# A change to a kernel

A Trainium2 kernel in raw Bass. Each change is traced through the code before it is run; then its result is given, and at the end why.

## The inputs

From the reference program:

~~~python
D_MODEL = 1024
BATCH = 1
SEQ = 128
DEPTH = 2
DEC_BATCH = 1
DEC_SEQ = 256
PAST_LEN = 128
GRID_W = 64
GROUP_W = D_MODEL // 4
HEAD_DIM = 64
MIX_W = 4 * GROUP_W
CONV_W = GROUP_W
MLA_HEADS = GROUP_W // HEAD_DIM
MLA_NOPE = HEAD_DIM
MLA_ROPE = HEAD_DIM // 2
MLA_V = HEAD_DIM
Q_LORA = D_MODEL // 4
KV_LORA = D_MODEL // 8
RET_HEADS = GROUP_W // HEAD_DIM
RET_DK = HEAD_DIM
RET_DV = HEAD_DIM
RET_CHUNK = 64
POOL_WINDOWS = (2, 4, 8, 16)
POOL_GROUPS = 4
POOL_CH = GROUP_W // POOL_GROUPS
PEER_HEADS = 8
PEER_N_KEYS = 128
PEER_EXPERTS = PEER_N_KEYS * PEER_N_KEYS
PEER_TOPK = 16
PEER_QDIM = 128
PEER_HALF = PEER_QDIM // 2
ROPE_BASE = 10000.0
AXIS_PAIRS = MLA_ROPE // 4
Q_BLOCK = 128
TOKEN_BLOCK = 128
EPS = 1e-6
OFF_MLA = 3 * CONV_W
OFF_RET = OFF_MLA + Q_LORA + KV_LORA + MLA_ROPE
OFF_POOL = OFF_RET + 4 * GROUP_W
IN_COLS = OFF_POOL + GROUP_W
kernel_name = 'hybrid_diffusion_prefix_step'
~~~

The reference program's inputs, by name, type and shape:

~~~text
x_prompt: float32 [1, 128, 1024]
x_sample: float32 [1, 256, 1024]
cache_mla_ckv: float32 [1, 2, 128, 128]
cache_mla_krope: float32 [1, 2, 128, 32]
state_ret: float32 [1, 2, 2, 4, 64, 64]
c: float32 [1, 1024]
c_ctx: float32 [1024]
w_mod: float32 [2, 1024, 6144]
b_mod: float32 [2, 6144]
norm1: float32 [2, 1024]
norm2: float32 [2, 1024]
w_in: float32 [2, 1024, 2464]
conv_w: float32 [2, 3, 256]
mla_q_norm: float32 [2, 256]
mla_w_uq: float32 [2, 256, 4, 96]
mla_kv_norm: float32 [2, 128]
mla_w_uk: float32 [2, 128, 4, 64]
mla_w_uv: float32 [2, 128, 4, 64]
ret_decay_logit: float32 [2, 2, 4]
pool_w: float32 [2, 4, 64, 64]
pool_scale: float32 [2, 256]
w_out: float32 [2, 1024, 1024]
peer_w_q: float32 [2, 1024, 1024]
peer_subkeys: float32 [2, 8, 2, 128, 64]
peer_u: float32 [2, 16384, 1024]
peer_v: float32 [2, 16384, 1024]
norm_f: float32 [1024]
~~~

## The kernel

This version passes the check below. Parts that the changes do not touch are left out, as marked.

~~~python
from contextlib import ExitStack
import numpy as np
import concourse.bass as bass
from concourse import mybir
F32 = mybir.dt.float32
U32 = mybir.dt.uint32
ALU = mybir.AluOpType
ACT = mybir.ActivationFunctionType
AX = mybir.AxisListType.X
P = 128
D = 1024
DC = D // P
DEPTH = 2
SEQ = 128
DEC = 256
PAST = 128
GROUP_W = D // 4
HD = 64
HEADS = GROUP_W // HD
ROPE = HD // 2
QK = HD + ROPE
Q_LORA = D // 4
KV_LORA = D // 8
GRID_W = 64
WINDOWS = (2, 4, 8, 16)
EPS = 1e-6
SM_SCALE = float(QK) ** -0.5
K_SCALE = float(HD) ** -0.5
OFF_MLA = 3 * GROUP_W
OFF_RET = OFF_MLA + Q_LORA + KV_LORA + ROPE
OFF_POOL = OFF_RET + 4 * GROUP_W
LAT = Q_LORA + KV_LORA + ROPE
PEER_H = 8
N_KEYS = 128
EXPERTS = N_KEYS * N_KEYS
TOPK = 16
PICKS = PEER_H * TOPK
LOWEST = -3.0e38
# ... lines 39 to 61 stand in the diff
    kind, *a = stage
    if kind == "start":
        return [(1, [("vec",)])]
    if kind == "modrow":
        return [(7, [("modrow", *a)])]
    if kind == "modcol":
        return [(1, [("modcol", *a)])]
    if kind == "modscale":
        return [(1, [])]
    if kind == "keys":
        return [(2, [("sk", a[0], b) for b in range(2)])]
    if kind == "decay":
        return [(6, [])]
    if kind == "ln":
        got = [(4, []), (3, [("xnT", *a, b) for b in range(2)])]
        return got + ([(3, [("h2tok", a[1], b) for b in range(2)])] if a[0] == 2 else [])
# ... lines 78 to 84 stand in the diff
    ts, nt = TILES[m], len(TILES[m])
    if kind == "in":
        got = [(6, [("zm", t)]) for t in ts] + [(1.7 * nt, [("a", m, f)]) for f in range(6)]
        got += [(3.4, [("zp", t)]) for t in ts] + [(1.7 * nt, [("rqk", m, f)]) for f in range(4)]
        got += [(3.4, [("rk", m)])] if STREAM[m] == 0 else []
        return got + [(7, [("rvg", t)]) for t in ts]
    if kind == "mla":
        got = [(3, [])] * nt
        got += [(2, ([("ctxT", m)] if STREAM[m] and t == ts[0] else []) + [("latT", t)]) for t in ts]
        for t in ts:
            got += [(3, [("q", t)]), (2, [("qT", t)])]
        got += [(4, [("kT", m, h) for h in range(HEADS)]), (2, [("v", m, k) for k in range(nk_of(m))])]
        for t in ts:
            got += [(5, [("sc", t, h) for h in range(HEADS)]), (4, [])]
            got += [(2, [("pT", t, 2 * p), ("pT", t, 2 * p + 1), ("o", t, p)]) for p in range(2)]
        return got
    if kind == "conv":
        return [(4, [])]
    if kind == "ret":
        got = [(1, [("inn", m, 0, i) for i in range(nt)])]
        for h in range(HEADS):
            got.append((2, [("inn", m, h + 1, i) for i in range(nt) if h + 1 < HEADS] + [("oh", m, h)]))
        got += [(1, []), (2, [("st", m)])] if STREAM[m] == 0 else []
        for t in ts:
            got += [(2, []), (1, [("yrT", t)])]
        return got
    if kind == "pool":
        return [(3, [("pl", m, b) for b in range(2)]), (2, [("plo", m, b) for b in range(2)])]
    if kind == "out":
        return [(4, [("gate", 1, m, b) for b in range(2)])] + [(8, [("mix", t, b)]) for b in range(2) for t in ts]
    assert kind == "q"
    return [(1.7 * nt, [("qp", m, h)]) for h in range(PEER_H)]
def weight_blocks(stage):
    kind, *a = stage
    if kind == "modrow":
        yield ("w_mod", a[0], [(512 * a[1], 512)], ("modrow", *a))
    elif kind == "in":
        m = a[0]
        last = TILES[m][-1]
# ... lines 124 to 134 left out
def announced(stage):
    kind, *a = stage
    if kind == "start":
        yield from [("cond", 0), ("abs_logit", 0), ("log1p", 0), ("decay_log", 0)]
# ... lines 139 to 191 left out
    elif kind == "pool":
        for p in range(2):
            yield ("pooled", (a[0], p))
            yield ("y_pool", (a[0], p))
    elif kind == "out":
        yield from (("gate", (1, a[0], b)) for b in range(2))
        yield from (("mixed", t) for t in TILES[a[0]])
    elif kind == "q":
        yield from (("qp", (a[0], h)) for h in range(PEER_H))
    elif kind == "score":
        yield from (("scores", (a[0], b)) for b in range(4))
    elif kind == "topk":
        yield from [("gate_arg", a[0]), ("gate_exp", a[0]), ("picked", a[0])]
    elif kind == "finish":
        yield from (("gate", (2, a[0], b)) for b in range(2))
        yield ("updated", a[0])
        if a[0] >= 3:
            yield ("sumsq", ("final", a[0]))
            yield ("std", ("final", a[0]))
            yield ("final", a[0])
def mod_stages(l, js):
    return [(kind, l, j) for j in js for kind in ("modrow", "modcol")]
def mixers(m):
    return [("mla", m), ("conv", m), ("ret", m), ("pool", m)]
def choose(t):
    return [("score", t), ("topk", t)]
def schedule():
    def beats_of(stages):
        return [(w, (stage, i)) for stage in stages for i, (w, _) in enumerate(beats(stage))]
    def side_by_side(stages, others):
        main, side = beats_of(stages), beats_of(others)
        total, n, at, got = sum(w for w, _ in main), len(side), 0, []
        for w, beat in main:
            got.append(beat)
            at += w
            while side and n - len(side) < n * at / total:
                got.append(side.pop(0)[1])
        return got + [beat for _, beat in side]
# ... lines 230 to 244 stand in the diff
    order += side_by_side(mixers(0), mod_stages(0, range(4, 10)) + [("modscale", 0, 2)])
    order += [beat for _, beat in beats_of([("out", 0), ("ln", 2, 0), ("q", 0)] + choose(0))]
    order += along(0, [("ln", 1, 1), ("ln", 1, 2), ("in", 1)] + mixers(1) + [("out", 1), ("ln", 2, 1), ("ln", 2, 2), ("q", 1)]
                   + choose(1) + mod_stages(0, range(10, 12)))
    order += along(1, [("finish", 0)] + choose(2) + mod_stages(1, range(12))
                   + [("modscale", 1, 1), ("modscale", 1, 2), ("keys", 1), ("decay", 1)])
    order += along(2, [("finish", 1), ("ln", 1, 3), ("in", 2)] + mixers(2) + [("out", 2), ("ln", 2, 3), ("q", 2)] + choose(3))
    order += along(3, [("finish", 2), ("ln", 1, 4), ("ln", 1, 5), ("in", 3)] + mixers(3)
                   + [("out", 3), ("ln", 2, 4), ("ln", 2, 5), ("q", 3)] + choose(4))
    order += along(4, [("finish", 3)] + choose(5))
# ... lines 255 to 260 stand in the diff
    bank, blocks, value, total, before = {}, [], {}, {}, {}
    n, last_gate = 0, None
    for what, i, *_ in order:
        if what == "groups":
            continue
        for key in beats(what)[i][1]:
            bank[key] = (n % ring, n // ring)
            n += 1
        if i == 0:
            blocks += list(weight_blocks(what))
            for name, key in announced(what):
                total[name] = total.get(name, 0) + 1
                value[name, key] = total[name]
            if what[0] in ("out", "finish"):
                before[what] = last_gate
                last_gate = what
    blocks.sort(key=lambda b: bank[b[3]][1] * ring + bank[b[3]][0])
    return ring, order, bank, blocks, value, total, before
def hybrid_step(nc, a, c, outs):
    y_prompt, y_sample, new_ckv, new_krope, new_state = outs
    RING, ORDER, BANK, BLOCKS, VALUE, TOTAL, GATE_BEFORE = plan()
    WSLOTS = 2
    block_at = {}
    for n, (what, layer, cols, last) in enumerate(BLOCKS):
        block_at[what, layer, last] = n
    landed_at, per_slot = [], [0] * WSLOTS
    for n, (_, _, cols, _) in enumerate(BLOCKS):
        per_slot[n % WSLOTS] += 16 * len(cols)
        landed_at.append(per_slot[n % WSLOTS])
    with ExitStack() as ctx:
        def sb(name, shape, dt=F32):
            return ctx.enter_context(nc.sbuf_tensor(name, shape, dt))
        def sem(name):
            return ctx.enter_context(nc.semaphore(name))
        ident = sb("ident", [P, P])
        iota16 = sb("iota16", [P, TOPK])
        pos3 = sb("pos3", [P, 2, 3])
        cs = sb("cs", [P, 2, 2, ROPE])
        band = sb("band", [P, 3, 4, P])
# ... lines 300 to 306 stand in the diff
        w_ukv = sb("w_ukv", [P, 2, GROUP_W])
        w_pool = sb("w_pool", [P, 2, HD])
        s0 = sb("s0", [P, 2, 2 * HD])
        ctx_ckv = sb("ctx_ckv", [P, KV_LORA])
        ctx_kr = sb("ctx_kr", [P, ROPE])
        normf = sb("normf", [P, D])
        skT = sb("skT", [P, PEER_H, N_KEYS])
        modc = sb("modc", [P, DEPTH, 48, 2])
        moda = sb("moda", [P, DEPTH, 2, 2, DC])
        decay = sb("decay", [P, HEADS, 3 * P])
        dcol = sb("dcol", [P, 2, HEADS, 3])
        x = sb("x", [P, 3, D])
        h2 = sb("h2", [P, 3, D])
        hT = sb("hT", [P, DC, DEC])
        yT = hT
        xn = sb("xn", [P, D])
        gate_row = sb("gate_row", [P, D])
        wring = sb("wring", [P, WSLOTS, DC, 512])
        mrow = sb("mrow", [2, 2, 512])
        za = sb("za", [P, 6, DEC])
        rqk = sb("rqk", [P, 4, DEC])
        zm = sb("zm", [P, 2, LAT])
        zp = sb("zp", [P, 2, GROUP_W])
        rv = sb("rv", [P, 2, 2, GROUP_W])
        scratch = sb("scratch", [P, 6144])
        at = [0]
        def part(n):
            at[0] += n
            return scratch[:, at[0] - n:at[0]]
        lat = part(2 * 384).rearrange("p (i n) -> p i n", i=2)
        q_tok = part(384)
        qlT = part(512).rearrange("p (k n) -> p k n", k=2)
        ckvT = part(384)
        qT = part(1024).rearrange("p (h n) -> p h n", h=4)
        kT = part(4 * 384).rearrange("p (h n) -> p h n", h=4)
        vtok = part(768).rearrange("p (k n) -> p k n", k=3)
        pooled = part(512).rearrange("p (b n) -> p b n", b=2)
        rk = part(256)
        assert at[0] <= 6144, at[0]
        at[0] = 0
        s_sb = part(2048)
        cand = part(2048)
        tv = part(256).rearrange("p (n k) -> p n k", k=TOPK)
        ti = part(256).bitcast(U32).rearrange("p (n k) -> p n k", k=TOPK)
        tif = part(256).rearrange("p (n k) -> p n k", k=TOPK)
        cv = part(128).rearrange("p (n k) -> p n k", k=TOPK)
        sel = part(128).bitcast(U32).rearrange("p (n k) -> p n k", k=TOPK)
        sel2 = part(256).bitcast(U32).rearrange("p (q n) -> p q n", q=2)
        self_ = part(256).rearrange("p (q n) -> p q n", q=2)
        e12 = part(256).rearrange("p (q n) -> p q n", q=2)
        assert at[0] <= 6144, at[0]
# ... lines 358 to 368 left out
        eidx = sb("eidx", [P, 2, PICKS], U32)
        gates = sb("gates", [P, 2, PICKS])
        ubuf = sb("ubuf", [P, SLOTS, D])
        vbuf = sb("vbuf", [P, SLOTS, D])
        dot = sb("dot", [P, G])
        act_dot = sb("act_dot", [P, G])
        coef = sb("coef", [P, 2, G])
        diag = sb("diag", [P, DIAGS, P])
# ... lines 377 to 436 left out
        dve_done = sem("dve_done")
# ... lines 438 to 455 left out
        def beat_of(i, stage, running, body, *args):
            if i == 0:
                running[stage] = body(*args)
            if running[stage] is None:
                assert len(beats(stage)) == 1, stage
            else:
                assert next(running[stage], "over") is None, stage
                if i == len(beats(stage)) - 1:
                    assert next(running[stage], "over") == "over", stage
# ... lines 465 to 468 left out
        SMALL.append((ident[:, :], c["ident"]))
        SMALL.append((iota16[:, :], c["iota16"].partition_broadcast(P)))
        SMALL.append((pos3[:, :, :], c["pos3"]))
        SMALL.append((cs[:, :, :, :], c["rope"]))
        SMALL.append((band[:, :, :, :], c["band"]))
        SMALL.append((edge[:, :, :, :], c["edge"]))
        SMALL.append((logit[:, 0, :], a["ret_decay_logit"].rearrange("l r h -> (l r h)").partition_broadcast(P)))
        SMALL.append((normf[:, :], a["norm_f"].partition_broadcast(P)))
        N_SMALL = len(SMALL)
        def layer_loads(l):
# ... lines 479 to 483 left out
            for g in range(2):
                half = slice(HD * g, HD * g + HD)
                loads.append((w_pool[half, :, :], a["pool_w"][l, g:4:2].rearrange("q i o -> i q o")))
                for r in range(2):
                    loads.append((s0[half, :, HD * r:HD * r + HD], a["state_ret"][0, l, r, g:4:2].rearrange("q k v -> k q v")))
# ... lines 489 to 500 left out
        def _(sp):
            for r0, n, src in ROWS:
                sp.dma_start(vec_rows[r0:r0 + n, 0, :], src).then_inc(rows_landed, 16)
            sp.dma_start(vec_rows[0:96, 1, :], a["b_mod"].rearrange("l (k p) -> (l k) p", p=P)).then_inc(rows_landed, 16)
            def weight(n):
                what, layer, cc, last = BLOCKS[n]
# ... lines 507 to 509 left out
                for c0, w in cc:
                    sp.dma_start(wring[:, n % WSLOTS, :, off:off + w],
                                 a[what][layer].rearrange("(k p) n -> p k n", p=P)[:, :, c0:c0 + w])\
                      .then_inc(w_landed[n % WSLOTS], 16)
                    off += w
            for dst, src in SMALL[:1]:
                sp.dma_start(dst, src).then_inc(small_landed, 16)
            for n in range(WSLOTS):
                weight(n)
            for dst, src in SMALL[1:]:
                sp.dma_start(dst, src).then_inc(small_landed, 16)
# ... lines 521 to 523 left out
            def layer_constants(l):
                for dst, src in layer_loads(l):
                    sp.dma_start(dst, src).then_inc(layer_landed, 16)
# ... lines 527 to 530 left out
            for stage, i, *_ in ORDER:
                if stage == "groups" or i:
# ... lines 533 to 537 left out
                for what, layer, _, last in weight_blocks(stage):
                    while n <= block_at[what, layer, last]:
# ... lines 540 to 542 left out
        def _(pe):
            def weights(what, layer, last):
                n = block_at[what, layer, last]
                pe.wait_ge(w_landed[n % WSLOTS], landed_at[n])
                return wring[:, n % WSLOTS, :, :]
            def start(_):
# ... lines 549 to 554 left out
                pe.wait_ge(cond_ready, nth("cond", 0))
            def modrow(l, j):
# ... lines 557 to 560 left out
                for k in range(DC):
                    mm = pe.matmul(ps[0:2, :], cond[:, :, k], w[:, k, :], start=(k == 0), stop=(k == DC - 1))
# ... lines 563 to 581 left out
            def ln(which, t):
                i, cc = tok(M_OF[t], t)
# ... lines 584 to 603 left out
            def project(m):
# ... lines 605 to 607 left out
                def by_token(key, t, w, c0, n):
                    _, cc = tok(m, t)
                    pe.wait_ge(bank_free[slot(*key)], use(*key))
                    ps = psum[slot(*key)]
                    for k in range(DC):
                        mm = pe.matmul(ps[:, 0:n], hT[:, k, cc], w[:, k, c0:c0 + n], start=(k == 0), stop=(k == DC - 1))
                    mm.then_inc(bank_filled[slot(*key)], 1)
                def by_feature(key, w, c0):
                    pe.wait_ge(bank_free[slot(*key)], use(*key))
                    ps = psum[slot(*key)]
                    for k in range(DC):
                        mm = pe.matmul(ps[:, 0:T], w[:, k, c0:c0 + P], hT[:, k, 0:T], start=(k == 0), stop=(k == DC - 1))
# ... lines 620 to 648 left out
            def mla(m):
# ... lines 650 to 702 left out
                for t in TILES[m]:
                    _, cc = tok(m, t)
# ... lines 705 to 730 left out
            def ret(m):
# ... lines 732 to 773 left out
                for t in TILES[m]:
                    i, _ = tok(m, t)
# ... lines 776 to 822 left out
            def out(m):
# ... lines 824 to 827 left out
                for b in range(2):
                    w = weights("w_out", LAYER[m], ("mix", TILES[m][-1], b))
                    for t in TILES[m]:
                        _, cc = tok(m, t)
# ... lines 832 to 835 left out
                        for k in range(DC):
                            mm = pe.matmul(ps[:, :], yT[:, k, cc], w[:, k, :], start=(k == 0), stop=(k == DC - 1))
                        mm.then_inc(bank_filled[slot("mix", t, b)], 1)
                        yield
            def query(m):
# ... lines 841 to 843 left out
                for b in range(2):
                    w = weights("peer_w_q", LAYER[m], ("qp", m, 4 * b + 3))
                    for i in range(4):
# ... lines 847 to 849 left out
                        for k in range(DC):
                            mm = pe.matmul(ps[:, 0:T], w[:, k, P * i:P * i + P], hT[:, k, 0:T], start=(k == 0), stop=(k == DC - 1))
                        mm.then_inc(bank_filled[slot(*key)], 1)
                        yield
            def score(t):
                m = M_OF[t]
                _, cc = tok(m, t)
# ... lines 857 to 865 left out
            def finish(t):
                gate(2, t, LAYER[M_OF[t]], STREAM[M_OF[t]])
# ... lines 868 to 870 left out
            def groups(t, lo, hi):
                def group(i, first, last):
                    rows = [r for r in range(G) if not on_vector(PICKS * t + G * i + r)]
                    for r in rows:
                        n = tensor_rows(PICKS * t + G * i + r)
                        pe.wait_ge(v_landed[r], 16 * (NG * t + i + 1))
                        pe.wait_ge(diag_built, n)
                        for b in range(2):
                            mm = pe.matmul(ysum[:, b, :], diag[:, (n - 1) % DIAGS, :], vbuf[:, r, 512 * b:512 * b + 512],
# ... lines 880 to 887 left out
                if hi == NG:
                    group(NG - 1, False, True)
            running = {}
            for stage, i, *more in ORDER:
                if stage == "groups":
                    groups(i, *more)
# ... lines 894 to 919 left out
                elif kind == "finish":
                    beat_of(i, stage, running, finish, *n)
        @block.scalar
        def _(act):
            def std(key, *parts):
                act.wait_ge(sumsq_ready, nth("sumsq", key))
                for dst, src, n in parts:
                    ins = act.activation(dst, src, ACT.Sqrt, scale=1.0 / n, bias=EPS)
                ins.then_inc(std_ready, 1)
            def start(_):
                act.wait_ge(small_landed, 16 * N_SMALL)
                act.wait_ge(bank_filled[slot("vec")], use("vec"))
                act.activation(cols[:, :], psum[slot("vec")][:, 0:VC + 96], ACT.Copy)\
                   .then_inc(bank_free[slot("vec")], 1)
                act.wait_ge(bank_free[slot("vec")], use("vec") + 1)
                act.activation(cond[:, :, :], cols[:, 0:16].rearrange("p (s k) -> p s k", s=2), ACT.Silu).then_inc(cond_ready, 1)
                act.wait_ge(cond_ready, nth("cond", 0))
# ... lines 937 to 965 left out
            def ln(which, t):
                m = M_OF[t]
                l, s = LAYER[m], STREAM[m]
                _, cc = tok(m, t)
# ... lines 970 to 994 left out
            def project(m):
# ... lines 996 to 1008 left out
                for t in TILES[m]:
                    i, _ = tok(m, t)
# ... lines 1011 to 1026 left out
                for t in TILES[m]:
                    i, _ = tok(m, t)
# ... lines 1029 to 1035 left out
            def mla(m):
# ... lines 1037 to 1047 left out
                for t in TILES[m]:
# ... lines 1049 to 1055 left out
                    for k in range(2):
                        act.activation(qlT[:, k, cc], ps[:, P * k:P * k + P], ACT.Identity,
                                       scale=cols[:, QNORM + 2 * l + k:QNORM + 2 * l + k + 1])
# ... lines 1059 to 1063 left out
                for t in TILES[m]:
                    _, cc = tok(m, t)
# ... lines 1066 to 1086 left out
                for t in TILES[m]:
                    _, cc = tok(m, t)
# ... lines 1089 to 1114 left out
            def ret(m):
# ... lines 1116 to 1129 left out
                for t in TILES[m]:
                    _, cc = tok(m, t)
# ... lines 1132 to 1141 left out
            def pool_(m):
# ... lines 1143 to 1151 left out
                for b in range(2):
                    act.wait_ge(bank_filled[slot("plo", m, b)], use("plo", m, b))
                    act.activation(yT[:, 6 + b, 0:T], psum[slot("plo", m, b)][:, 0:T], ACT.Identity, scale=cols[:, POOLS + 2 * l + b:POOLS + 2 * l + b + 1])\
                       .then_inc(bank_free[slot("plo", m, b)], 1)
                    act.wait_ge(bank_free[slot("plo", m, b)], use("plo", m, b) + 1)
                    act.sem_inc(y_pool_ready, 1)
                yield
            def gate(which, n):
                kind, last = GATE_BEFORE["out" if which == 1 else "finish", n] or (None, None)
                if kind == "out":
                    act.wait_ge(mixed_ready, nth("mixed", TILES[last][-1]))
                elif kind == "finish":
                    act.wait_ge(updated_ready, nth("updated", last))
                for b in range(2):
                    act.wait_ge(bank_filled[slot("gate", which, n, b)], use("gate", which, n, b))
                    act.activation(gate_row[:, 512 * b:512 * b + 512], psum[slot("gate", which, n, b)][:, 0:512], ACT.Copy)\
                       .then_inc(bank_free[slot("gate", which, n, b)], 1)
                    act.wait_ge(bank_free[slot("gate", which, n, b)], use("gate", which, n, b) + 1)
                    act.sem_inc(gate_ready, 1)
            def out(m):
                gate(1, m)
                yield
                for t in TILES[m]:
                    yield
                    yield
            def query(m):
                T = P * len(TILES[m])
                for h in range(PEER_H):
                    act.wait_ge(bank_filled[slot("qp", m, h)], use("qp", m, h))
                    act.activation(qpT[:, h, 0:T], psum[slot("qp", m, h)][:, 0:T], ACT.Copy)\
                       .then_inc(bank_free[slot("qp", m, h)], 1)
                    act.wait_ge(bank_free[slot("qp", m, h)], use("qp", m, h) + 1)
                    act.sem_inc(qp_ready, 1)
                    yield
            def score(t):
                if t:
                    act.wait_ge(picked_ready, nth("picked", t - 1))
                if STREAM[M_OF[t]] == 0:
                    act.wait_ge(cache_stored, 32 * (LAYER[M_OF[t]] + 1))
                for b in range(4):
                    act.wait_ge(bank_filled[slot("s", t, b)], use("s", t, b))
                    act.activation(s_sb[:, 512 * b:512 * b + 512], psum[slot("s", t, b)][:, 0:512], ACT.Copy)\
                       .then_inc(bank_free[slot("s", t, b)], 1)
# ... lines 1195 to 1205 stand in the diff
                yield
                if t >= 3:
                    std(("final", t), (stat[:, 1:2], stat[:, 0:1], D))
                    act.wait_ge(final_ready, nth("final", t))
                    dst = y_prompt[0] if t == 3 else y_sample[0, P * (t - 4):P * (t - 4) + P, :]
                    act.dma_start(dst, xn[:, :]).then_inc(y_stored, 16)
                    yield
            def groups(t, lo, hi):
                def group(i):
                    act.wait_ge(u_free, PICKS * t + G * i + G)
                    act.activation(act_dot[:, :], dot[:, :], ACT.Gelu_apprx_tanh).then_inc(gelu_done, 1)
                    for r in range(G):
                        if r == 0:
                            act.wait_ge(coef_done, i + (NG * t + 1))
                        if on_vector(PICKS * t + G * i + r):
                            continue
                        n = tensor_rows(PICKS * t + G * i + r)
                        if n > DIAGS:
                            act.wait_ge(v_free, n - DIAGS)
                        act.activation(diag[:, (n - 1) % DIAGS, :], ident[:, :], ACT.Copy, scale=coef[:, i % 2, r:r + 1]).then_inc(diag_built, 1)
                for i in range(lo, hi):
                    group(i)
            running = {}
            for stage, i, *more in ORDER:
                if stage == "groups":
                    groups(i, *more)
                    continue
                kind, *n = stage
                if kind == "start":
                    beat_of(i, stage, running, start, *n)
                elif kind == "modrow":
                    beat_of(i, stage, running, modrow, *n)
                elif kind == "keys":
                    beat_of(i, stage, running, keys, *n)
                elif kind == "decay":
                    beat_of(i, stage, running, decay_, *n)
                elif kind == "ln":
                    beat_of(i, stage, running, ln, *n)
# ... lines 1244 to 1257 left out
                elif kind == "topk":
                    beat_of(i, stage, running, topk, *n)
                elif kind == "finish":
                    beat_of(i, stage, running, finish, *n)
# ... lines 1262 to 1265 left out
        def _(dve):
            steps = [0]
            def counted():
                steps[0] += 1
                return 1
# ... lines 1271 to 1275 left out
            def start(_):
# ... lines 1277 to 1288 left out
                dve.wait_ge(cond_ready, nth("cond", 0))
            def modcol(l, j):
# ... lines 1291 to 1293 left out
                bias = cols[:, BMOD + 48 * l + 4 * j:BMOD + 48 * l + 4 * j + 4]
# ... lines 1295 to 1297 left out
            def modscale(l, which):
                kind = SC1 if which == 1 else SC2
                for s in range(2):
                    ins = dve.scalar_tensor_tensor(out=moda[:, l, which - 1, s, :], in0=modc[:, l, 8 * kind:8 * kind + 8, s],
                                                   scalar=1.0, in1=cols[:, NORM[which] + 8 * l:NORM[which] + 8 * l + 8],
# ... lines 1303 to 1334 left out
            def project(m):
                for t in TILES[m]:
                    i, _ = tok(m, t)
# ... lines 1338 to 1344 left out
                for _ in range(6 + len(TILES[m]) + 4):
# ... lines 1346 to 1354 left out
            def rope(dst, src, i, heads, tmp):
                def table(k):
                    return cs[:, i, k, :].unsqueeze(1).to_broadcast([P, heads, ROPE])
                dve.tensor_tensor(tmp, src, table(0), ALU.mult).then_inc(dve_done, counted())
                dve.wait_ge(dve_done, steps[0])
                hs = tmp2[:, 0:heads * ROPE].rearrange("p (h a o e) -> p h a o e", h=heads, a=2, o=2)
                sv = src.rearrange("p h (a o e) -> p h a o e", a=2, o=2)
# ... lines 1362 to 1368 left out
            def mla(m):
                l, s, nk = LAYER[m], STREAM[m], nk_of(m)
                for t in TILES[m]:
                    i, _ = tok(m, t)
# ... lines 1373 to 1391 left out
                for t in TILES[m]:
                    i, _ = tok(m, t)
# ... lines 1394 to 1426 left out
            def conv(m):
# ... lines 1428 to 1432 left out
                for f in range(2):
                    def w(tap):
                        k = CONVW + 6 * l + 2 * tap + f
                        return cols[:, k:k + 1]
# ... lines 1437 to 1453 left out
            def ret(m):
# ... lines 1455 to 1506 left out
                for t in TILES[m]:
                    i, _ = tok(m, t)
                    o = o_tok[:, i, :].rearrange("p (h n) -> p h n", h=HEADS)
                    sq = xn[:, 512:768].rearrange("p (h n) -> p h n", h=HEADS)
                    def per_head(v):
                        return v.unsqueeze(2).to_broadcast([P, HEADS, HD])
                    dve.tensor_reduce(stat[:, 20:24], o, AX, ALU.add).then_inc(dve_done, counted())
                    dve.wait_ge(dve_done, steps[0])
                    dve.tensor_scalar(stat[:, 20:24], stat[:, 20:24], 1.0 / HD, None, ALU.mult).then_inc(dve_done, counted())
                    dve.wait_ge(dve_done, steps[0])
                    dve.tensor_tensor(o, o, per_head(stat[:, 20:24]), ALU.subtract).then_inc(dve_done, counted())
                    dve.wait_ge(dve_done, steps[0])
                    dve.tensor_tensor(sq, o, o, ALU.mult).then_inc(dve_done, counted())
                    dve.wait_ge(dve_done, steps[0])
                    dve.tensor_reduce(stat[:, 24:28], sq, AX, ALU.add).then_inc(dve_done, counted())
                    dve.wait_ge(dve_done, steps[0])
                    rstd(stat[:, 28:32], ("ret", t))
                    dve.tensor_tensor(o, o, per_head(stat[:, 28:32]), ALU.mult).then_inc(dve_done, counted())
                    dve.wait_ge(dve_done, steps[0])
                    dve.tensor_tensor(o_tok[:, i, :], o_tok[:, i, :], rv[:, i, 1, :], ALU.mult).then_inc(ret_out_ready, 1)
                    dve.wait_ge(ret_out_ready, nth("ret_out", t))
                    yield
                    yield
            def out(m):
                yield
                for b in range(2):
                    dve.wait_ge(gate_ready, nth("gate", (1, m, b)))
                    hb = slice(512 * b, 512 * b + 512)
                    for t in TILES[m]:
                        key = ("mix", t, b)
                        dve.wait_ge(bank_filled[slot(*key)], use(*key))
                        ps = psum[slot(*key)]
                        dve.tensor_tensor(xn[:, hb], ps[:, :], gate_row[:, hb], ALU.mult).then_inc(bank_free[slot(*key)], 1)
                        dve.wait_ge(bank_free[slot(*key)], use(*key) + 1)
                        ins = dve.tensor_tensor(x[:, XBUF[t], hb], x[:, XBUF[t], hb], xn[:, hb], ALU.add)
                        if b:
                            ins.then_inc(mixed_ready, 1)
                            dve.wait_ge(mixed_ready, nth("mixed", t))
                        else:
                            ins.then_inc(dve_done, counted())
# ... lines 1547 to 1573 stand in the diff
                    dve.wait_ge(scores_ready, nth("scores", (t, b)))
                yield from best16([tv[:, k, :] for k in range(16)], [ti[:, k, :] for k in range(16)],
                       [s_sb[:, N_KEYS * k:N_KEYS * k + N_KEYS] for k in range(16)])
                tvh = tv[:, :, :].rearrange("p (q h) k -> p h q k", q=2)
                dve.tensor_tensor(cand.rearrange("p (h i j) -> p h i j", h=PEER_H, i=TOPK),
                                       tvh[:, :, 0, :].unsqueeze(3).to_broadcast([P, PEER_H, TOPK, TOPK]),
                                       tvh[:, :, 1, :].unsqueeze(2).to_broadcast([P, PEER_H, TOPK, TOPK]), ALU.add).then_inc(dve_done, counted())
                dve.wait_ge(dve_done, steps[0])
                yield
                yield from best16([cv[:, h, :] for h in range(PEER_H)], [sel[:, h, :] for h in range(PEER_H)],
                       [cand[:, 256 * h:256 * h + 256] for h in range(PEER_H)])
                dve.tensor_copy(stat[:, 32:40], cv[:, :, 0]).then_inc(dve_done, counted())
                dve.wait_ge(dve_done, steps[0])
                dve.tensor_tensor(cv[:, :, :], cv[:, :, :], stat[:, 32:40].unsqueeze(2).to_broadcast([P, PEER_H, TOPK]),
                                      ALU.subtract).then_inc(gate_arg_ready, 1)
                dve.wait_ge(gate_arg_ready, nth("gate_arg", t))
                dve.tensor_copy(tif[:, :, :], ti[:, :, :]).then_inc(dve_done, counted())
                sf = sel[:, :, :].rearrange("p h k -> p (h k)")
                dve.tensor_scalar(sel2[:, 0, :], sf, 4, None, ALU.logical_shift_right).then_inc(dve_done, counted())
                dve.tensor_scalar(sel2[:, 1, :], sf, 15, None, ALU.bitwise_and).then_inc(dve_done, counted())
                dve.wait_ge(dve_done, steps[0])
                dve.tensor_copy(self_[:, :, :], sel2[:, :, :]).then_inc(dve_done, counted())
                dve.wait_ge(dve_done, steps[0])
                yield
                tih = tif[:, :, :].rearrange("p (q h) k -> p h q k", q=2)
                hot = s_sb.rearrange("p (n j) -> p n j", j=TOPK)
                hot4 = s_sb.rearrange("p (h k j) -> p h k j", h=PEER_H, k=TOPK)
                for q in range(2):
# ... lines 1602 to 1609 stand in the diff
                dve.tensor_scalar(e12[:, 0, :], e12[:, 0, :], float(N_KEYS), float(l * EXPERTS), ALU.mult, ALU.add).then_inc(dve_done, counted())
                dve.wait_ge(dve_done, steps[0])
                dve.tensor_tensor(eidx[:, t % 2, :], e12[:, 0, :], e12[:, 1, :], ALU.add).then_inc(dve_done, counted())
                dve.wait_ge(dve_done, steps[0])
                dve.wait_ge(gate_exp_ready, nth("gate_exp", t))
                dve.tensor_reduce(stat[:, 40:48], cv[:, :, :], AX, ALU.add).then_inc(dve_done, counted())
                dve.wait_ge(dve_done, steps[0])
                dve.reciprocal(stat[:, 40:48], stat[:, 40:48]).then_inc(dve_done, counted())
                dve.wait_ge(dve_done, steps[0])
                dve.tensor_tensor(gates[:, t % 2, :].rearrange("p (h k) -> p h k", h=PEER_H), cv[:, :, :],
                                      stat[:, 40:48].unsqueeze(2).to_broadcast([P, PEER_H, TOPK]), ALU.mult).then_inc(picked_ready, 1)
                dve.wait_ge(picked_ready, nth("picked", t))
                yield
            def finish(t):
                dve.wait_ge(v_free, tensor_rows(PICKS * t + PICKS - 1))
                if t >= 4:
                    dve.wait_ge(y_stored, 16 * (t - 3))
                for b in range(2):
                    dve.wait_ge(gate_ready, nth("gate", (2, t, b)))
                    hb = slice(512 * b, 512 * b + 512)
                    dve.tensor_tensor(xn[:, hb], ysum[:, b, :], acc[:, hb], ALU.add).then_inc(dve_done, counted())
                    dve.wait_ge(dve_done, steps[0])
                    dve.tensor_tensor(xn[:, hb], xn[:, hb], gate_row[:, hb], ALU.mult).then_inc(dve_done, counted())
                    dve.wait_ge(dve_done, steps[0])
                    ins = dve.tensor_tensor(x[:, XBUF[t], hb], x[:, XBUF[t], hb], xn[:, hb], ALU.add)
                    if b:
                        ins.then_inc(updated_ready, 1)
                        dve.wait_ge(updated_ready, nth("updated", t))
                    else:
                        ins.then_inc(dve_done, counted())
                        dve.wait_ge(dve_done, steps[0])
                yield
                if t >= 3:
                    xt = x[:, XBUF[t], :]
                    dve.tensor_tensor_reduce(xn[:, :], xt, xt, 1.0, 0.0, ALU.mult, ALU.add, stat[:, 0:1]).then_inc(dve_done, counted())
                    dve.wait_ge(dve_done, steps[0])
                    rstd(stat[:, 1:2], ("final", t))
                    dve.scalar_tensor_tensor(out=xn[:, :], in0=xt, scalar=stat[:, 1:2], in1=normf[:, :],
                                                 op0=ALU.mult, op1=ALU.mult).then_inc(final_ready, 1)
                    dve.wait_ge(final_ready, nth("final", t))
                    yield
            def groups(t, lo, hi):
                def add_rows(i):
                    for r in range(G):
                        n = PICKS * t + G * i + r
                        if not on_vector(n):
                            continue
                        dve.wait_ge(v_landed[r], 16 * (NG * t + i + 1))
                        if vector_rows(n) - 1 == (vector_rows(PICKS * t - 1) if t else 0):
                            dve.tensor_scalar(acc[:, :], vbuf[:, r, :], coef[:, i % 2, r:r + 1], None, ALU.mult).then_inc(v_added, 1)
                        else:
                            dve.wait_ge(v_added, vector_rows(n) - 1)
                            dve.scalar_tensor_tensor(out=acc[:, :], in0=vbuf[:, r, :], scalar=coef[:, i % 2, r:r + 1], in1=acc[:, :],
                                                     op0=ALU.mult, op1=ALU.add).then_inc(v_added, 1)
                def group(i):
                    for r in range(G):
                        dve.wait_ge(u_landed[r], 16 * (NG * t + i + 1))
# ... lines 1667 to 1670 left out
                    dve.wait_ge(gelu_done, NG * t + i + 1)
                    dve.tensor_tensor(coef[:, i % 2, :], act_dot[:, :], gates[:, t % 2, G * i:G * i + G], ALU.mult).then_inc(coef_done, 1)
                    dve.wait_ge(coef_done, NG * t + i + 1)
# ... lines 1674 to 1678 left out
                if hi == NG:
                    add_rows(NG - 1)
                    dve.wait_ge(v_added, vector_rows(PICKS * t + PICKS - 1))
            running = {}
            for stage, i, *more in ORDER:
                if stage == "groups":
                    groups(i, *more)
# ... lines 1686 to 1707 left out
                elif kind == "topk":
                    beat_of(i, stage, running, topk, *n)
                elif kind == "finish":
                    beat_of(i, stage, running, finish, *n)
        @block.gpsimd
        def _(pool):
            def peer(t):
# ... lines 1715 to 1718 left out
                def fetch_u(p):
                    held = PICKS * t + p - SLOTS
# ... lines 1721 to 1723 left out
                def fetch_v(p):
                    held = PICKS * t + p - SLOTS
                    if held >= 0 and on_vector(held):
                        pool.wait_ge(v_added, vector_rows(held))
# ... lines 1728 to 1730 left out
                for p in range(G):
                    fetch_u(p)
                for p in range(G, PICKS):
                    fetch_u(p)
                    fetch_v(p - G)
                for p in range(PICKS - G, PICKS):
                    fetch_v(p)
            for t in range(len(M_OF)):
# ... lines 1739 to 1774 left out
def kernel(**inputs):
# ... lines 1776 to 1779 left out
    def declare(prefix, named):
        aps = {}
        for name, v in named.items():
            v = np.ascontiguousarray(v)
            arrays[f"{prefix}_{name}_dram"] = v
            aps[name] = nc.dram_tensor(f"{prefix}_{name}_dram", v.shape, mybir.dt.from_np(v.dtype), kind="ExternalInput").ap()
# ... lines 1786 to 1793 left out
~~~

## The check

Each version is built for the chip and then run in the instruction-level simulator with its race detector on. The run must end, and the outputs must be finite and agree with the reference within bounds. A version can fail by a data race, a semaphore race, a deadlock, NaN or inf, wrong values, a read of memory that it has not written, or a refusal by the build. The simulator fills memory that was never written with NaN and refuses most reads of bytes that still belong to an earlier tile. The race detector takes semaphore waits and drains, with what follows from them, as order. Queue order serves between TensorE's matmuls and transposes, except in the row-tile case below; on another engine it does not order a compute instruction's write after an earlier compute instruction's read, whatever the distance. It also counts as data races, when nothing orders them, two engines on one PSUM bank and 32-partition quadrant, reads included; two matmuls from different row tiles of one tiling mode into one bank and quadrant; and two Pool instructions in which different Q7 cores both read or both write the same 16 partitions, the cores being counted from each operand's start partition. A wait on an engine's compute instruction covers its earlier compute instructions. Most reads of SBUF or PSUM bytes last written under another tensor's name are refused, padding included.

## Change 1, to the kernel above

~~~diff
--- before.py
+++ after.py
@@ -39,23 +39,15 @@
 G = 4
 SLOTS = G
 NG = PICKS // G
-DIAGS = 3
-GAP_US = 6
+DIAGS = 4
+HEAVY_US = 3
+TAIL = 2
 TILES = [[0], [1, 2], [3], [4, 5]]
 STREAM = [0, 1, 0, 1]
 LAYER = [0, 0, 1, 1]
 M_OF = [0, 1, 1, 2, 3, 3]
 XBUF = [0, 1, 2, 0, 1, 2]
 SH1, SC1, G1, SH2, SC2, G2 = range(6)
-def on_vector(n):
-    return n % 4 == 3
-VECTOR_ROWS = [0]
-for _n in range(len(M_OF) * PICKS):
-    VECTOR_ROWS.append(VECTOR_ROWS[-1] + on_vector(_n))
-def vector_rows(n):
-    return VECTOR_ROWS[n + 1]
-def tensor_rows(n):
-    return n + 1 - VECTOR_ROWS[n + 1]
 def nk_of(m):
     return 1 if STREAM[m] == 0 else 3
 def beats(stage):
@@ -78,7 +70,7 @@
     if kind == "score":
         return [(4, [("s", a[0], b) for b in range(4)])]
     if kind == "topk":
-        return [(1.5, [])] * 15
+        return [(3.3, [])] * 10 + [(2.9, [])] + [(2.4, [])] * 10 + [(1.9, [])] + [(2.9, [])] * 6 + [(1.6, [])]
     if kind == "finish":
         return [(4, [("gate", 2, a[0], b) for b in range(2)])] + ([(4, [])] if a[0] >= 3 else [])
     m = a[0]
@@ -230,15 +222,13 @@
     def along(t, stages):
         work = beats_of(stages)
         total = sum(w for w, _ in work)
-        gaps = 1
-        while gaps < NG and total / gaps > GAP_US:
-            gaps *= 2
-        got, at, n = [], 0, NG // gaps
-        for gap in range(gaps):
-            while work and (at * gaps < total * (gap + 1) or gap == gaps - 1):
+        got, at = [], 0
+        for i in range(NG):
+            while work and ((at + work[0][0] / 2) * (NG - TAIL) < total * (i + 1) or i == 0 and work[0][1] == (("finish", t - 1), 0)):
                 at += work[0][0]
                 got.append(work.pop(0)[1])
-            got.append(("groups", t, gap * n, gap * n + n))
+            got.append(("groups", t, i, i + 1))
+        assert not work
         return got
     order = [beat for _, beat in beats_of([("start", 0)] + mod_stages(0, range(4)) + [("modscale", 0, 1), ("ln", 1, 0)])]
     order += side_by_side([("in", 0)], [("decay", 0), ("keys", 0)])
@@ -255,6 +245,27 @@
     order += along(5, [("finish", 4)])
     order += [beat for _, beat in beats_of([("finish", 5)])]
     return order
+def vector_share():
+    share, heavy, picking = {}, 0, False
+    for what, i, *more in schedule():
+        if what == "groups":
+            share[i, more[0]] = 0 if picking else 2 if heavy > HEAVY_US else 1
+            heavy, picking = 0, False
+        elif what[0] == "topk":
+            picking = True
+        else:
+            heavy += beats(what)[i][0]
+    return share
+VECTOR_SHARE = vector_share()
+def on_vector(n):
+    return n % G >= G - VECTOR_SHARE[n // PICKS, n % PICKS // G]
+VECTOR_ROWS = [0]
+for _n in range(len(M_OF) * PICKS):
+    VECTOR_ROWS.append(VECTOR_ROWS[-1] + on_vector(_n))
+def vector_rows(n):
+    return VECTOR_ROWS[n + 1]
+def tensor_rows(n):
+    return n + 1 - VECTOR_ROWS[n + 1]
 def plan():
     ring = 6
     order = schedule()
@@ -300,7 +311,7 @@
         edge = sb("edge", [P, 2, 4, 8])
         VC = 68
         cols = sb("cols", [P, VC + 96])
-        cond = sb("cond", [P, 2, DC])
+        cond = cols[:, 0:2 * DC].rearrange("p (s k) -> p s k", s=2)
         logit = sb("logit", [P, 4, 16])
         kvn = sb("kvn", [P, KV_LORA])
         w_uq = sb("w_uq", [P, 2, HEADS * QK])
@@ -1195,11 +1206,11 @@
                     act.wait_ge(bank_free[slot("s", t, b)], use("s", t, b) + 1)
                     act.sem_inc(scores_ready, 1)
             def topk(t):
-                for _ in range(12):
+                for _ in range(22):
                     yield
                 act.wait_ge(gate_arg_ready, nth("gate_arg", t))
                 act.activation(cv[:, :, :], cv[:, :, :], ACT.Exp).then_inc(gate_exp_ready, 1)
-                for _ in range(3):
+                for _ in range(7):
                     yield
             def finish(t):
                 gate(2, t)
@@ -1547,27 +1558,32 @@
                             dve.wait_ge(dve_done, steps[0])
                         yield
             def best16(vals, idx, src):
-                n = len(src)
-                for k in range(n):
-                    dve.max(vals[k][:, 0:8], src[k]).then_inc(dve_done, counted())
-                dve.wait_ge(dve_done, steps[0])
-                yield
-                for k in range(n):
-                    dve.max_index(idx[k][:, 0:8], vals[k][:, 0:8], src[k]).then_inc(dve_done, counted())
-                dve.wait_ge(dve_done, steps[0])
-                yield
-                for k in range(n):
-                    dve.match_replace(src[k], vals[k][:, 0:8], src[k], LOWEST).then_inc(dve_done, counted())
-                dve.wait_ge(dve_done, steps[0])
-                yield
-                for k in range(n):
-                    dve.max(vals[k][:, 8:16], src[k]).then_inc(dve_done, counted())
-                dve.wait_ge(dve_done, steps[0])
-                yield
-                for k in range(n):
-                    dve.max_index(idx[k][:, 8:16], vals[k][:, 8:16], src[k]).then_inc(dve_done, counted())
-                dve.wait_ge(dve_done, steps[0])
-                yield
+                halves = [range(len(src) // 2), range(len(src) // 2, len(src))]
+                for part in halves:
+                    for k in part:
+                        dve.max(vals[k][:, 0:8], src[k]).then_inc(dve_done, counted())
+                    dve.wait_ge(dve_done, steps[0])
+                    yield
+                for part in halves:
+                    for k in part:
+                        dve.max_index(idx[k][:, 0:8], vals[k][:, 0:8], src[k]).then_inc(dve_done, counted())
+                    dve.wait_ge(dve_done, steps[0])
+                    yield
+                for part in halves:
+                    for k in part:
+                        dve.match_replace(src[k], vals[k][:, 0:8], src[k], LOWEST).then_inc(dve_done, counted())
+                    dve.wait_ge(dve_done, steps[0])
+                    yield
+                for part in halves:
+                    for k in part:
+                        dve.max(vals[k][:, 8:16], src[k]).then_inc(dve_done, counted())
+                    dve.wait_ge(dve_done, steps[0])
+                    yield
+                for part in halves:
+                    for k in part:
+                        dve.max_index(idx[k][:, 8:16], vals[k][:, 8:16], src[k]).then_inc(dve_done, counted())
+                    dve.wait_ge(dve_done, steps[0])
+                    yield
             def topk(t):
                 l = LAYER[M_OF[t]]
                 for b in range(4):
@@ -1602,8 +1618,10 @@
                     dve.tensor_tensor(hot, self_[:, q, :].unsqueeze(2).to_broadcast([P, PICKS, TOPK]),
                                            iota16[:, :].unsqueeze(1).to_broadcast([P, PICKS, TOPK]), ALU.is_equal).then_inc(dve_done, counted())
                     dve.wait_ge(dve_done, steps[0])
+                    yield
                     dve.tensor_tensor(hot4, hot4, tih[:, :, q, :].unsqueeze(2).to_broadcast([P, PEER_H, TOPK, TOPK]), ALU.mult).then_inc(dve_done, counted())
                     dve.wait_ge(dve_done, steps[0])
+                    yield
                     dve.tensor_reduce(e12[:, q, :], hot, AX, ALU.add).then_inc(dve_done, counted())
                     dve.wait_ge(dve_done, steps[0])
                     yield
~~~

### Trace

1. Hunks in order.
 - Constants: `DIAGS` 3 to 4, `GAP_US` removed, `HEAVY_US` and `TAIL` added. The old `on_vector` tables are removed here and redefined after `schedule`.
 - `beats("topk")`: 15 entries become 10+1+10+1+6+1 = 29.
 - `along`: one `("groups", t, i, i + 1)` per group, with work placed by weight.
 - `vector_share`: 0, 1 or 2 vector rows per group. It touches `v_added`, `v_free`, `diag_built`, `vbuf`, `acc`, `ysum`.
 - `cond` becomes a view of `cols[:, 0:16]`.
 - ACT `topk`: 22 and 7 yields.
 - DVE `best16` is split into halves, and two yields are added per `q`.

2. Space. `diag` grows from 3 to 4 × 128 × 4 = 2048 B, which is +512, and `cond` gives back 64. The net is 448 B per partition. Several allocations stand in left-out lines, so the total cannot be formed. The growth is small.

3. Can the `cond` alias corrupt anything? ACT writes all of `cols` from the bank, increments `bank_free`, and waits `use("vec") + 1`. Only then does Silu read `cols[:, 0:16]` and write the same 16 elements in the same order, then increment `cond_ready`. PE and DVE both wait `cond_ready` in their start. The matmul operand `cond[:, :, k]` is [P, 2] with step 8, as before. Columns visible in later reads (`BMOD`, `NORM`, `QNORM`, `CONVW`, `POOLS`) hold parameters; the raw condition vector is read only by Silu in the printed lines. The bytes carry one tensor name. No fault here.

4. Do the topk yields match 29 on both engines? `beat_of` needs exactly one yield per beat.
 - DVE: `best16` gives 5 loops × 2 halves = 10 (beats 0-9). The `cand` yield is beat 10, the second `best16` is beats 11-20, and gate_arg plus the copies is beat 21. `q` = 0, 1 with three yields each takes beats 22-27, and the last part is beat 28. That is 29.
 - ACT: 22 yields put the Exp in beat 22, then 7 more. That is 29.
 - The Exp waits gate_arg from DVE beat 21, and DVE waits `gate_exp` in beat 28. Neither waits on a later beat, so the assertions and this exchange hold.

5. `best16` halves: 16 sources give 0-7 and 8-15, and 8 give 0-3 and 4-7. `max_index` on half 0 follows `max` on both halves with waits `dve_done >= steps[0]`. `match_replace` on any `src[k]` comes after both `max_index` halves were waited. The name `part` is local to `best16`. The new yields in the `q` loop each follow a `dve_done` wait, and ACT `score`, which rewrites `s_sb`, waits `picked`.

6. `along`. Does any work get lost or placed too late? At i = 29 the test is `(at + w/2) * 30 < total * 30`. It is true for every remaining beat, since at + w/2 < total. So `assert not work` holds and groups 30, 31 have none before them. At i = 0 the extra clause pops `(("finish", t-1), 0)`. For t = 5, total = 8: beat 0 goes before group 0, and beat 1 needs 6·30 = 180 < 8(i+1), giving i = 22. The stage order is unchanged, so bank numbers from `plan` stay as they were.

7. `vector_share` keys. An entry unpacks as what = "groups", i = t, more = [lo, hi], giving key (t, lo). All 6 × 32 exist. `n % PICKS // G` is the group. For t = 0, group 0 follows `choose(0)`, so picking is true and the share is 0. `on_vector` is n % 4 >= 4, never true, so there are four tensor rows. Shares 1 and 2 leave rows 0-2 and 0-1. Row 0 is always tensor, and ACT's `coef_done` wait at `r == 0` still guards its diag reads.

8. Does the four-row group deadlock on diag? ACT builds row n once `v_free >= n - 4`. The PE's `group(NG - 1, False, True)` at `hi == NG` suggests it runs one group behind; the loop head is left out. Suppose it does. For t = 0: group 0 has rows 1-4, with no wait as n is not above 4. If group 1 also has four, row 8 needs 4, the last row of group 0, which PE runs in slot 1. A group never has more than four rows, so n - 4 never exceeds the last row of the previous group. From a two-row group into a four-row one, the last row's need is exactly that previous group's last row. With `DIAGS` 3 the fourth row would have waited on its own group; 4 removes that.

9. Does Pool feed this? Pool issues `fetch_u(4i+r)`, then `fetch_v(4(i-1)+r)`. The latter waits on group i-2's row: `v_added >= vector_rows(held)` when on DVE. The other branch is left out. DVE's adds lag similarly by the printed `add_rows(NG - 1)`. Group i-2's adds need only v loads issued after `fetch_u` of group i-1, whose own need is the dots of i-2. Nothing there waits forward.

10. `acc`. Which vector row initialises it when group 0 has none? The test `vector_rows(n) - 1 == vector_rows(PICKS*t - 1)` finds the first vector row of the tile wherever it falls, and later rows wait `v_added >= vector_rows(n) - 1`. Every tile has one, since tail group 31 has share 1. The earlier read of `acc` in `finish(t-1)` is beat 0, ahead of group 0, and closed by `dve_done`.

11. `ysum` for the next tile. The first matmul waits `diag_built`, which follows ACT's wait on `coef_done`, a DVE increment later than the `finish` reads. A wait on an engine's compute instruction covers its earlier compute instructions, so neither the bank nor the data races. The exact `start=` expression is left out; row 0 is first in every group, as before.

12. `coef[:, i % 2]` rewritten at group i+2. Can it race with reads of group i? DVE waits `gelu_done`. ACT's gelu comes after its diag builds of group i, and it waited `u_free` from DVE dots of group i+2, issued after the adds of group i. Both readers are covered, whatever the share.

13. `diag` slot reuse: n and n-4 share (n-1) % 4, and `v_free >= n - 4` covers PE's read. `vbuf` slot r changing consumer between groups: the load of group i waits on whichever engine consumed group i-1, and that consumer waited on its landing. `eidx` is rewritten two tiles later, after `finish` waited `v_free` for the tile's tensor rows and DVE waited `u_landed` for every row and `v_landed` for its own rows.

14. Weighing. No printed line yields a fault. The riskiest new access is the fourth diag build in a share-0 group, closed by `act.wait_ge(v_free, n - DIAGS)` with `DIAGS` = 4. The residue is space and the left-out start/stop flags of the PE group. The forecast is a pass.

Verdict before the run: it passes the check (chance of passing: 84 in 100).

### Result

The version passed the check. It also gave the right result on a Trainium2 chip.

## Why change 1 passed

A near version deadlocked:

~~~text
DeadlockException: Deadlock detected!
simulate(): machine quiescent with 7 timeline(s) still parked — deadlock:
  Core 0: PE waits for ACT, ACT waits for PE.
  Core 0: PE is stuck at I-858 (EventSemaphore, just before kernel.py:624): hT_ready (Sem125) is 3 and must be >= 4. ACT I-5532 (EventSemaphore, just before kernel.py:1227) would add 1, but comes 11 instructions after I-5518, where ACT is stuck; 8 more instructions would add to it.
  Core 0: ACT is stuck at I-5518 (Activation, kernel.py:1236): v_free (Sem179) is 0 and must be >= 1. PE I-870 (Matmult, kernel.py:890) would add 1, but comes 11 instructions after I-858, where PE is stuck; 559 more instructions would add to it.
[cut]
~~~

From that version to this one:

~~~diff
--- before.py
+++ after.py
@@ -40,5 +40,5 @@
 SLOTS = G
 NG = PICKS // G
-DIAGS = 3
+DIAGS = 4
 HEAVY_US = 3
 TAIL = 2
@@ -312,5 +312,5 @@
         VC = 68
         cols = sb("cols", [P, VC + 96])
-        cond = sb("cond", [P, 2, DC])
+        cond = cols[:, 0:2 * DC].rearrange("p (s k) -> p s k", s=2)
         logit = sb("logit", [P, 4, 16])
         kvn = sb("kvn", [P, KV_LORA])
~~~

The place that could most easily have broken is a group with no vector row. `share[i, more[0]] = 0 if picking` gives t = 0, group 0 share 0, because `choose(0)` precedes it, so all four rows go to TensorE. ACT must build four diagonals before it leaves that group. The old rule `n % 4 == 3` gave three tensor rows, which fitted `DIAGS = 3`.

In the near version row n = 4 meets `act.wait_ge(v_free, n - DIAGS)` with n - DIAGS = 1. The message shows exactly that: ACT I-5518 needs `v_free` >= 1. The increment is PE I-870, which comes after I-858, where PE waits for `hT_ready`, which ACT would raise only later. So PE reaches that matmul only after a later beat, as the trailing `group(NG - 1, False, True)` suggests.

With `DIAGS = 4`, row 4 takes no wait. Any later row needs at most `v_free >= n - 4`, and a group has at most four tensor rows, so that is never beyond the last row of the previous group. This rule comes from the code and the message.

The `cond` view is the other differing line. The waits on `bank_free` and `cond_ready` order it. It saves 64 B against 512 B more for `diag`; whether it was needed for space is not run.

The trace in hindsight. The forecast was right. Step 8 decided it: it says that with `DIAGS` 3 "the fourth row would have waited on its own group", and the near version's message shows just that wait, for n = 4. 

Steps 8, 9, 12 and 13 leaned on left-out lines: PE's and DVE's one-group lag and the tensor branch of `fetch_v`. The message supports the PE lag at group 0, and the pass shows no cycle or race on the others. The pass also settles step 2's open space total for the build, and the unseen PE `start=` flags of step 11, since the values agreed both in the check and on the chip.

To carry over. When a change lets one group put more rows through a ring of slots whose consumer runs a group later in program order, compare the largest number of rows per group with the ring depth: a producer that must wait on its own group can deadlock with a consumer that waits on the producer's later work.
